# A change to a kernel

A Trainium2 kernel in Tile. Each change is traced through the code before it is run; then its result is given, and at the end why.

## The inputs

From the reference program:

~~~python
D_MODEL = 1024
BATCH = 1
SEQ = 1024
DEPTH = 1
CHUNK = 64
LEFT_CHUNKS = 8
BAND = (LEFT_CHUNKS + 1) * CHUNK
ATT_HEADS = 8
ATT_HEAD_DIM = 64
ATT_WIDTH = ATT_HEADS * ATT_HEAD_DIM
MAX_REL = 128
LRU_WIDTH = D_MODEL
LRU_BLOCKS = 16
LRU_BLOCK = LRU_WIDTH // LRU_BLOCKS
CONV_WIDTH = 4
LRU_C = 8.0
D_FF = 2816
N_SUB = 3
EPS = 1e-6
PROJ_SIZES = (ATT_WIDTH, ATT_WIDTH, ATT_WIDTH, LRU_WIDTH, LRU_WIDTH, D_MODEL, D_MODEL)
PROJ_WIDTH = sum(PROJ_SIZES)
kernel_name = "hybrid_chunked_attn_rglru_macaron_block"
_drawn_inputs = setup_inputs
def setup_inputs(seed: int = 0) -> dict:
    key = jax.random.key(seed)
    ks = jax.random.split(key, 24)
    L, D, F, W = DEPTH, D_MODEL, D_FF, LRU_WIDTH
    nrm = lambda k, shape, fan_in: jax.random.normal(k, shape, jnp.float32) * (fan_in ** -0.5)
    u = jax.random.uniform(ks[20], (L, W), jnp.float32, 0.9, 0.999)
    p = u ** (1.0 / LRU_C)
    lam = jnp.log(p) - jnp.log1p(-p)
    return {
        "x": jax.random.normal(ks[0], (BATCH, SEQ, D), jnp.float32),
        "c": jax.random.normal(ks[1], (BATCH, D), jnp.float32),
        "w_ada": nrm(ks[2], (L, D, N_SUB * 3 * D), D) * 0.5,
        "b_ada": 0.02 * jax.random.normal(ks[3], (L, N_SUB * 3 * D), jnp.float32),
        "norm_pre": 1.0 + 0.05 * jax.random.normal(ks[4], (L, N_SUB, D), jnp.float32),
        "norm_post": 1.0 + 0.05 * jax.random.normal(ks[5], (L, N_SUB, D), jnp.float32),
        "ffn1_w_gu": nrm(ks[6], (L, D, 2 * F), D),
        "ffn1_w_down": nrm(ks[7], (L, F, D), F),
        "w_in": nrm(ks[8], (L, D, PROJ_WIDTH), D),
        "rel_bias": 0.5 * jax.random.normal(ks[9], (L, ATT_HEADS, 2 * MAX_REL + 1), jnp.float32),
        "conv_w": nrm(ks[10], (L, CONV_WIDTH, W), CONV_WIDTH),
        "conv_b": 0.02 * jax.random.normal(ks[11], (L, W), jnp.float32),
        "lru_wa": nrm(ks[12], (L, LRU_BLOCKS, LRU_BLOCK, LRU_BLOCK), LRU_BLOCK),
        "lru_ba": 0.02 * jax.random.normal(ks[13], (L, W), jnp.float32),
        "lru_wx": nrm(ks[14], (L, LRU_BLOCKS, LRU_BLOCK, LRU_BLOCK), LRU_BLOCK),
        "lru_bx": 0.02 * jax.random.normal(ks[15], (L, W), jnp.float32),
        "lru_lambda": lam,
        "w_att_o": nrm(ks[16], (L, ATT_WIDTH, D), ATT_WIDTH),
        "w_rec_o": nrm(ks[17], (L, W, D), W),
        "w_out": nrm(ks[18], (L, D, D), D),
        "ffn2_w_gu": nrm(ks[19], (L, D, 2 * F), D),
        "ffn2_w_down": nrm(ks[21], (L, F, D), F),
    }
def setup_inputs(seed=0):
    import zlib
    import numpy as np
    out = dict(_drawn_inputs(seed))
    spreads = {}
    factors = {'norm_post': 3.156, 'rel_bias': 3.193, 'conv_b': 3.043, 'lru_ba': 26.935, 'lru_bx': 8.0}
    for name, (base, spread) in spreads.items():
        noise = np.random.default_rng([zlib.crc32(name.encode()), seed]).standard_normal(out[name].shape)
        drawn = base * np.exp(spread * noise) if base else spread * noise
        out[name] = __import__('jax').numpy.asarray(drawn.astype(out[name].dtype))
    for name, factor in factors.items():
        out[name] = (out[name] * factor).astype(out[name].dtype)
    return out
~~~

## The kernel

This version passes the check below. Parts that the changes do not touch are left out, as marked.

~~~python
from contextlib import ExitStack
from functools import partial
from types import SimpleNamespace
import concourse.bass as bass
import concourse.tile as tile
from concourse import mybir
from concourse.masks import make_identity
from concourse._compat import with_exitstack
F32 = mybir.dt.float32
F32R = mybir.dt.float32r
BF16 = mybir.dt.bfloat16
AF = mybir.ActivationFunctionType
# ... lines 13 to 19 left out
DRAM = bass.MemoryType.DRAM
P = 128
S = 1024
D = 1024
KB = D // P
SB = S // P
DFF = 2816
NF = DFF // P
HEADS = 8
HD = 64
AW = 512
EPS = 1e-6
NEG = -1e30
# ... lines 33 to 39 stand in the diff
DIRECT = {0: 4, 2: 3}
CHUNKS = (2, 4, 3, 3, 3, 4, 3)
@with_exitstack
def kernel_body(
    ctx: ExitStack,
    tc: tile.TileContext,
    x, c, w_ada, b_ada, norm_pre, norm_post, ffn1_w_gu, ffn1_w_down, w_in, rel_rows,
# ... lines 47 to 49 left out
):
# ... lines 51 to 54 left out
    w_in = w_in[0]
    cpool = ctx.enter_context(tc.tile_pool(name="cpool", bufs=1))
    hpool = ctx.enter_context(tc.tile_pool(name="hpool", bufs=16))
    wpool = ctx.enter_context(tc.tile_pool(name="wpool", bufs=4))
    pool = ctx.enter_context(tc.tile_pool(name="pool", bufs=1))
    dpool = ctx.enter_context(tc.tile_pool(name="dpool", bufs=1, space=DRAM))
    cnt = [0]
    tmp = [None]
    def nm(s):
        cnt[0] += 1
        return f"{s}_{cnt[0]}"
    def t4(name, dtype=F32, shape=(P, 1024)):
        return pool.tile(list(shape), dtype, tag="t4", bufs=22, name=nm(name))
    def tu(name, dtype=F32, shape=(P, 1024)):
        return tmp[0].tile(list(shape), dtype, tag="u", bufs=3, name=nm(name))
    def tv(name, shape=(P, 512)):
        return tmp[0].tile(list(shape), F32, tag="v", bufs=2, name=nm(name))
    def small(name, n=1):
# ... lines 73 to 80 stand in the diff
    nbank = [6]
    def bank(name):
        return ps[0].tile([P, 512], F32, tag="ps", bufs=nbank[0], name=nm(name))
    def trbank(name):
        return ps[0].tile([P, 512], F32, tag="tr", bufs=2, name=nm(name))
    colsA = cpool.tile([P, 104], F32, name="colsA")
    colsB = cpool.tile([P, 64], F32, name="colsB")
    def load_columns():
# ... lines 89 to 96 left out
        nc.tensor.transpose(pa[:, 8:104], rowsA[0:96, :], ident[0:96, 0:96])
        nc.vector.tensor_copy(colsA[:, 8:104], pa[:, 8:104])
        nc.vector.tensor_scalar(colsA[:, 16:24], colsA[:, 16:24], 1.0, None, op0=ALU.add)
    def load_columns_b():
        rowsB = tu("rowsB", shape=(P, P))
# ... lines 102 to 123 stand in the diff
            self.specs, self.ahead, self.got = specs, ahead, {}
            self.order = list(specs)
            self.n = 0
        def fetch(self, n):
            while self.n < min(n, len(self.order)):
                k = self.order[self.n]
                self.got[k] = self.specs[k]()
                self.n += 1
# ... lines 132 to 137 left out
    gtile = [None, None, None]
    def ada_acc(v, alloc):
        acc = alloc("acc")
        for k in range(KB):
            raw = wpool.tile([P, 1024], F32, tag="raw", bufs=3, name=nm("rawa"))
# ... lines 143 to 152 left out
        acc = None
        for acc in ada_acc(v, tu):
# ... lines 155 to 161 left out
        sub, kind = divmod(v, 3)
# ... lines 163 to 174 left out
        for half in range(2):
# ... lines 176 to 197 left out
    def ada_set(j, pc):
        col = slice(j, j + 1)
        nc.vector.scalar_tensor_tensor(
            acol[0][:, col], pc[:, 1:2], colsA[:, 16 + j : 17 + j], colsA[:, 80 + j : 81 + j], op0=ALU.add, op1=ALU.mult
        )
# ... lines 203 to 208 stand in the diff
        for acc in ada_acc(v, alloc):
            if acc is None:
                yield
        g = tmp[0].tile([P, D], F32, tag="gate", bufs=1, name=nm("gate"))
        gtile[sub] = g
        bb = tu("bb")
# ... lines 215 to 226 stand in the diff
        for _ in range(n):
            while bgq:
                try:
                    next(bgq[0])
                    break
                except StopIteration:
                    bgq.pop(0)
    def bg_flush():
        while bgq:
            bg()
    def rstd_of(src, eps):
        junk = tmp[0].tile([P, D], BF16, tag="junk", bufs=2, name=nm("junk"))
        r = small("rstd")
        nc.scalar.activation(junk, src, AF.Square, scale=D ** -0.5, accum_out=r)
        nc.gpsimd.tensor_scalar(r, r, eps, None, op0=ALU.add)
        nc.gpsimd.tensor_tensor(r, r, nhalf, op=ALU.pow)
        return r
    def new_h():
# ... lines 245 to 254 stand in the diff
        h32 = tv("h32")
        if on_act:
            nc.scalar.activation(h32, pt, AF.Identity, bias=sf, scale=sc)
# ... lines 258 to 271 stand in the diff
            self.y, self.r, self.r2, self.xr = {}, {}, {}, {}
            self.ready = []
        def fetch(self, sb):
            if sb < SB and sb not in self.xr:
                self.xr[sb] = tu("xr")
                nc.sync.dma_start(self.xr[sb], self.xin[sb * P : (sb + 1) * P, :])
# ... lines 278 to 292 stand in the diff
            xr, y = self.xr[sb], self.y[sb]
            nc.vector.scalar_tensor_tensor(xr, y, self.r.pop(sb), xr, op0=ALU.mult, op1=ALU.add)
            nc.sync.dma_start(self.xout[sb * P : (sb + 1) * P, :], xr)
            if self.make:
                self.r2[sb] = rstd_of(xr, EPS)
        def norm(self, sb):
            if sb not in self.r2:
                return
            if sb in NORM_ACT:
                nc.scalar.activation(self.y[sb], self.xr[sb], AF.Copy, scale=self.r2.pop(sb))
            else:
# ... lines 304 to 316 stand in the diff
                    self.update(SB - 2)
                    self.norm(SB - 3)
                if i == 2:
                    self.update(SB - 1)
                    self.norm(SB - 2)
                if i == 5:
                    self.norm(SB - 1)
            self.drain(KB)
        def push_last(self, sb, y, pd):
# ... lines 326 to 331 left out
                junk = tmp[0].tile([P, D], BF16, tag="junk", bufs=2, name=nm("junk"))
# ... lines 333 to 345 left out
        sl = slice(sh * 512, (sh + 1) * 512)
        wh, wl = w
# ... lines 348 to 351 left out
        dst = [bank("pj") for _ in shs]
# ... lines 353 to 356 left out
    ORDER = (5, 1, 4, 6, 2, 3, 7)
    LAST_ORDER = (1, 6, 5, 4, 3, 2, 7)
    def ffn(sub, w_gu, w_down, hh, hl, xin, xout):
        w_gu, w_down = w_gu[0], w_down[0]
        act_d = dpool.tile([DFF, S], F32, name=f"act{sub}")
        direct = DIRECT[sub]
        h1, h2 = slice(0, 512), slice(512, 1024)
        wts, raws, acc = {}, {}, {}
# ... lines 365 to 371 left out
        def load(fb, i):
# ... lines 373 to 378 left out
            elif fb == 1 and sub == 0:
                raw = tu("sr", F32, shape)
            else:
                raw = wpool.tile(shape, F32, tag="raw", bufs=3, name=nm("raw"))
            c0 = i * DFF + fb * P
            nc.sync.dma_start(raw, w_gu[:, c0 : c0 + P].rearrange("(k p) n -> p k n", p=P))
            raws[fb, i] = raw, spare
        def cut(fb, i):
            if (fb, i) not in raws:
                return
            raw, spare = raws.pop((fb, i))
            shape = [P, KB, P]
            if spare:
                hi, lo = t4("sh", F32R, shape), t4("sl", F32R, shape)
# ... lines 393 to 399 stand in the diff
                if k == 0:
                    acc[fb, sh, i] = bank("pj")
                mm3(acc[fb, sh, i], wts[fb, i], k, hh[k], hl[k], sh, k == 0, k == KB - 1)
        def finish(fb, sh, alloc=None):
            gate_mul(fb, sh, acc.pop((fb, sh, 0)), acc.pop((fb, sh, 1)), alloc or tv)
# ... lines 405 to 408 left out
        def fetch(n):
            for fb in range(n):
                for i in range(2):
                    load(fb, i)
# ... lines 413 to 434 stand in the diff
            nc.vector.tensor_tensor(hl[k][:, sl], dif[kk][:, sl], hh[k][:, sl].bitcast(F32), op=ALU.subtract)
        summing = sums()
        def sum_step(n=1):
            for _ in range(n):
                next(summing, None)
        def moving(i, kk):
# ... lines 441 to 446 left out
        def mix(fb, i):
            if fb >= NF:
                return
            g, u = raws[fb, 0][0], raws[fb, 1][0]
            a, b, c, e = g[:, :4], g[:, 4:], u[:, :4], u[:, 4:]
            src = {1: (a, e, ALU.add), 2: (c, e, ALU.add), 3: a, 4: e,
                   5: (a, b, ALU.add), 6: (c, a, ALU.subtract), 7: (b, e, ALU.subtract)}[i]
            if i not in (3, 4):
                p, q, op = src
                src = tv("wsum", shape=(P, 4, P))
                nc.gpsimd.tensor_tensor(src, p, q, op=op)
            tag = ("wh", "wl")[ORDER.index(i) % 2]
            t = wpool.tile([P, 2, 4, P], F32R, tag=tag, bufs=4, name=nm("wm"))
            nc.scalar.copy(t[:, 0], src)
            nc.vector.tensor_tensor(t[:, 1], src, t[:, 0].bitcast(F32), op=ALU.subtract)
            mixed[fb, i] = t
# ... lines 463 to 506 left out
        def head():
            for fb in range(2):
                for k in range(KB):
                    part(fb, 0, k)
                    yield
                finish(fb, 0)
            for fb in range(2):
                for k in range(KB):
                    part(fb, 1, k)
                    sum_step()
                finish(fb, 1)
        def up_phase(started):
# ... lines 519 to 521 left out
                    cut(fb, i)
            for i in range(2):
                load(direct, i)
            for fb in range(started, direct):
                for k in range(KB):
# ... lines 527 to 547 stand in the diff
                def after(i):
                    mix(fb + 1, i)
                    if fb == NF - 1 and i in (6, 5, 4, 3):
                        down_w(0, (6, 5, 4, 3).index(i))
                block(fb, ORDER if fb < NF - 1 else LAST_ORDER, after)
# ... lines 553 to 556 left out
        chunks, fb0 = [], 0
# ... lines 558 to 560 left out
        yacc = [None] * SB
        parts = {}
        def down_w(ci, n):
            if ci >= len(chunks) or n >= 2 * len(chunks[ci]):
                return
            fb, kind = chunks[ci][n // 2], n % 2
            raw = wpool.tile([P, 1024], F32, tag="raw", bufs=3, name=nm("rawd"))
            nc.sync.dma_start(raw, (act_d, w_down)[kind][fb * P : (fb + 1) * P, :])
            if kind == 0 and 0 < ci < len(chunks) - 1:
                hi, lo = (hpool.tile([P, 1024], F32R, tag="h", bufs=16, name=nm("ah")) for _ in range(2))
            elif kind == 1 and ci % 2 == 1:
                hi, lo = (wpool.tile([P, 1024], F32R, tag=t, bufs=4, name=nm("dh")) for t in ("wh", "wl"))
            else:
                hi, lo = t4("dh", F32R), t4("dl", F32R)
# ... lines 575 to 620 stand in the diff
                down_phase(make, next_phase)
        return SimpleNamespace(
            run=run, load=load, cut=cut, part=part, finish=finish, sum_step=sum_step,
            fetch_raw=fetch_raw, fetch=fetch, head=head,
        )
    C_Q, C_K, C_V, C_XR, C_YR, C_GA, C_GR = 0, 512, 1024, 1536, 2560, 3584, 4608
    lru = {}
    def lru_constants():
        lam = colsB[:, 56:64]
        def col(n):
            return cpool.tile([P, KB], F32, name=f"sp_{n}")
# ... lines 632 to 647 left out
        v.tensor_scalar(ax, lam, -1.0, 0.0, op0=ALU.mult, op1=ALU.max)
        v.scalar_tensor_tensor(pl, pl, 2.0, ax, op0=ALU.mult, op1=ALU.add)
        cp, cm, ha, hx = (col(n) for n in ("cp", "cm", "ha", "hx"))
        v.tensor_scalar(cp, pl, 4.0, None, op0=ALU.mult)
        v.tensor_scalar(cm, pl, -4.0, None, op0=ALU.mult)
# ... lines 653 to 658 stand in the diff
            raw = wpool.tile([P, 2, P], F32, tag="raw", bufs=3, name=nm("rawg"))
            nc.gpsimd.memset(raw, 0.0)
            for i, w in enumerate((lru_wa, lru_wx)):
                for j in range(2):
                    nc.sync.dma_start(raw[j * HD : (j + 1) * HD, i, j * HD : (j + 1) * HD], w[0, 2 * b + j])
            hi = wpool.tile([P, 2, P], F32R, tag="wh", bufs=4, name=nm("gh"))
            lo = wpool.tile([P, 2, P], F32R, tag="wl", bufs=4, name=nm("gl"))
# ... lines 666 to 687 left out
                l = tmp[0].tile([P, 512], F32R, tag="junk", bufs=2, name=nm("xcl"))
# ... lines 689 to 715 left out
        def scan(b, st):
# ... lines 717 to 728 left out
            rh, rl = t4("rh", F32R), t4("rl", F32R)
            nc.scalar.copy(rh, a)
            nc.vector.tensor_tensor(rl, a, rh.bitcast(F32), op=ALU.subtract)
            rec_h.append(rh)
            rec_l.append(rl)
# ... lines 734 to 742 stand in the diff
                specs["x", b + 2] = partial(prep_cols, w_in, C_XR + (b + 2) * P)
                specs["y", b + 2] = partial(prep_cols, w_in, C_YR + (b + 2) * P)
        specs.update(tail)
        wts = Weights(specs)
        def head():
            for b in range(2):
                d = [bank("pj"), bank("pj")]
                for k in range(KB):
# ... lines 751 to 758 stand in the diff
            for kind, part in (("x", xr_part), ("y", yr_part)):
                (pj,) = proj(wts.got[kind, 0], hh, hl, (1,))
                part(0, 1, pj, st[0])
            conv(0, st[0])
            for b in range(KB):
# ... lines 764 to 775 left out
        return SimpleNamespace(fetch=wts.fetch, head=head, rest=rest)
    def rec_specs():
        specs = {}
# ... lines 779 to 786 left out
    def rec_out_phase(hh, hl, rec_h, rec_l, wts, part):
        def gate(n):
# ... lines 789 to 792 left out
        nxt = gate(0)
        for n in range(KB):
            tg = nxt
            if n + 1 < KB:
                nxt = gate(n + 1)
            pr = proj(wts["ro", n], rec_h, rec_l)
            for sh in range(2):
# ... lines 800 to 805 stand in the diff
            tc.tile_pool(name="psM", bufs=1, space=PSUM) as psM,
            tc.tile_pool(name="psS", bufs=1, space=PSUM) as psS,
            tc.tile_pool(name="psT", bufs=1, space=PSUM) as psT,
            tc.tile_pool(name="psV", bufs=2, space=PSUM) as psV,
            tc.tile_pool(name="tmpB", bufs=1) as tmpB,
        ):
# ... lines 812 to 815 left out
            def v_w(half, i):
                c0 = C_V + half * 256
# ... lines 818 to 924 left out
            def window(qb):
                kb0 = max(0, qb - 4)
                return kb0, (qb - kb0 + 1)
# ... lines 928 to 964 left out
                pt = psT.tile([P, 1024], F32, tag="pt", name=nm("ptr"))
# ... lines 966 to 998 left out
            def filler(p):
                for kind, n in plan[p]:
                    if kind == "qk":
                        yield from qk(n, qkt)
                    elif kind == "v":
                        yield from vproj(n, vts)
                    else:
                        yield from g_att(n)
            def weight_of(p):
                return sum({"qk": 96.0, "v": 96.0, "ga": 48.0}[k] for k, _ in plan[p])
            with tc.manual_schedule(engines={PE_ENGINE}):
# ... lines 1010 to 1016 left out
                gen, credit, rate = None, 0.0, 0.0
                def fill(share):
                    nonlocal gen, credit
                    credit += share
                    while gen is not None and credit > 0:
                        try:
                            credit -= next(gen)
                        except StopIteration:
                            gen = None
                def drain():
                    nonlocal gen, credit
# ... lines 1028 to 1046 stand in the diff
                    prev = (u, probs_t(u, pe_next))
                    pe_next = pe_after
                    fill(share * 0.5)
                fill(LEFT * 0.4)
                values(*prev)
                drain()
# ... lines 1053 to 1056 left out
    def merge_phase(hh, hl, att_h, att_l, tg_dram, n_ga, part):
        mh, ml = [None] * KB, [None] * KB
        order = list(range(n_ga, KB)) + list(range(n_ga))
        specs = {}
# ... lines 1061 to 1068 left out
        wts = Weights(specs)
# ... lines 1070 to 1077 left out
        nxt = gate(order[0])
        for i, n in enumerate(order):
# ... lines 1080 to 1082 left out
            if i + 1 < KB:
                nxt = gate(order[i + 1])
            pa = proj(wts["ao", n], att_h, att_l, n=4)
            for sh in range(2):
                sl = slice(sh * 512, (sh + 1) * 512)
                nc.vector.scalar_tensor_tensor(tg[:, sl], tg[:, sl], 1.0, pa[sh], op0=ALU.add, op1=ALU.mult)
            nc.vector.scalar_tensor_tensor(tg, pr, 0.25, tg, op0=ALU.mult, op1=ALU.add)
            h, l = t4("mh", F32R), t4("ml", F32R)
# ... lines 1091 to 1098 stand in the diff
        wts = Weights({
            (sh, dh, kp): partial(
                prep,
                w_out[0, kp * 256 : (kp + 1) * 256, dh * 512 : (dh + 1) * 512].rearrange("(t p) n -> p t n", p=P),
                [P, 2, 512],
# ... lines 1104 to 1107 left out
        def mm(dst, sb, w, kp):
            wh, wl = w
            tk = slice(sb * P, (sb + 1) * P)
# ... lines 1111 to 1115 left out
        def put(sb, dh, po):
            if dh == 0:
                ys[sb] = t4("y")
            nc.scalar.copy(ys[sb][:, dh * 512 : (dh + 1) * 512], po)
# ... lines 1120 to 1130 left out
        with tc.manual_schedule(engines=CORE_ENGINES):
# ... lines 1132 to 1139 left out
            for sb in range(4, SB):
                po = bank("po")
                for kp in range(4):
                    mm(po, sb, w[kp], kp)
                    if sb > 4:
                        epi.drain(1)
# ... lines 1146 to 1158 left out
        acc4 = tmp[0].tile([P, 2, 2, 2, P], F32, tag="gate", bufs=1, name=nm("acc4"))
# ... lines 1160 to 1172 left out
        def norm_x(sb, on_act=False):
# ... lines 1174 to 1183 left out
        def h_act(sh, k, on_act=True):
# ... lines 1185 to 1195 left out
        for sb in range(4):
# ... lines 1197 to 1286 left out
        for fb in (1, 2):
# ... lines 1288 to 1292 left out
    def skew_bias_rows():
        for h in range(HEADS):
            row = rel_rows[h : h + 1, :]
            src = bass.AP(tensor=row.tensor, offset=row.offset, ap=[[0, P], [1, 767]])
            nc.sync.dma_start(relrep[h : h + 1, :].rearrange("o (r t) -> (o r) t", t=767), src)
    x1 = dpool.tile([S, D], F32, name="x1")
    x2 = dpool.tile([S, D], F32, name="x2")
    with tc.tile_pool(name="psA", bufs=1, space=PSUM) as psA, tc.tile_pool(name="tmpA", bufs=1) as tmpA:
        ps[0], tmp[0] = psA, tmpA
        with tc.manual_schedule(engines=ALL_ENGINES):
# ... lines 1303 to 1334 stand in the diff
        'w_out', 'ffn2_w_gu', 'ffn2_w_down']
_OUTS = [((1, 1024, 1024), 'float32')]
def _layout(inputs):
    import numpy as _np
    d = {k: _np.ascontiguousarray(v) for k, v in inputs.items()}
    rb = d.pop("rel_bias")[0]
# ... lines 1341 to 1343 left out
def kernel(**inputs):
# ... lines 1345 to 1352 left out
    for name in _INS:
        a = data[name]
        arrays[f"in_{name}_dram"] = a
        args.append(nc.dram_tensor(f"in_{name}_dram", a.shape, _mybir.dt.from_np(a.dtype), kind="ExternalInput").ap())
    for i, (shape, dtype) in enumerate(_OUTS):
        dt = _mybir.dt.from_np(_np.dtype(dtype))
        args.append(nc.dram_tensor(f"out_{i}_dram", shape, dt, kind="ExternalOutput").ap())
# ... lines 1360 to 1364 left out
~~~

## The check

Each version is built for the chip and then run in the instruction-level simulator with its race detector on. The run must end, and the outputs must be finite and agree with the reference within bounds. A version can fail by a data race, a semaphore race, a deadlock, NaN or inf, wrong values, a read of memory that it has not written, or a refusal by the build. The simulator fills memory that was never written with NaN and refuses most reads of bytes that still belong to an earlier tile. Tile gives a tile its slot at its first write; tiles of one tag take their slots in the order in which the code first writes them, while other ready work may be reordered; a deadlock over slots is found when the kernel is built.

## Change 1, to the kernel above

~~~diff
--- before.py
+++ after.py
@@ -33,7 +33,9 @@
 HEAD_WAIT = 8
 YG_DVE = ()
 LATE = 6
-SHARE = (5, 5, 5, 5, 5)
+FIRST_NEEDS = (1,) * 8
+L_WAIT = 11
+SHARE = (3, 4, 4, 5, 5)
 LEFT = 40.0
 GATES = (2, 0, 2, 4)
 NORM_ACT = ()
@@ -73,8 +75,9 @@
         return cpool.tile([P, n], F32, tag=f"small{n}", bufs=12 if n == 1 else 2, name=nm(name))
     ident = cpool.tile([P, P], F32, name="ident")
     make_identity(nc, ident)
-    ones = cpool.tile([P, P], F32, name="ones")
-    nc.vector.memset(ones, 1.0)
+    ones_r = cpool.tile([P, P], F32R, name="ones_r")
+    nc.vector.tensor_scalar(ones_r, ident, 0.0, 1.0, op0=ALU.mult, op1=ALU.add)
+    ones = ones_r.bitcast(F32)
     nhalf = cpool.tile([P, 1], F32, name="nhalf")
     nc.vector.memset(nhalf, -0.5)
     ps = [None]
@@ -102,22 +105,27 @@
         nc.scalar.dma_start(rowsB[0:32, :], conv_w.rearrange("o j (k p) -> (o j k) p", p=P))
         for i, v in enumerate((conv_b, lru_ba, lru_bx, lru_lambda)):
             nc.scalar.dma_start(rowsB[32 + 8 * i : 40 + 8 * i, :], v.rearrange("o (k p) -> (o k) p", p=P))
+        yield
         pb = trbank("pb")
         nc.tensor.transpose(pb[:, 0:64], rowsB[0:64, :], ident[0:64, 0:64])
         nc.vector.tensor_copy(colsB, pb[:, 0:64])
+        yield
     def split(raw, hi, lo, eng=None):
         nc.scalar.copy(hi, raw)
         (eng or nc.vector).tensor_tensor(lo, raw, hi.bitcast(F32), op=ALU.subtract)
-    def prep(src, shape, eng=None):
+    def prep(src, shape, eng=None, spare=False):
         raw = wpool.tile(shape, F32, tag="raw", bufs=3, name=nm("raw"))
         nc.sync.dma_start(raw, src)
-        hi = wpool.tile(shape, F32R, tag="wh", bufs=4, name=nm("wh"))
-        lo = wpool.tile(shape, F32R, tag="wl", bufs=4, name=nm("wl"))
+        if spare:
+            hi, lo = t4("wh", F32R, shape), t4("wl", F32R, shape)
+        else:
+            hi = wpool.tile(shape, F32R, tag="wh", bufs=4, name=nm("wh"))
+            lo = wpool.tile(shape, F32R, tag="wl", bufs=4, name=nm("wl"))
         split(raw, hi, lo, eng)
         return hi, lo
-    def prep_cols(w, c0, rows=D, eng=None):
+    def prep_cols(w, c0, rows=D, eng=None, spare=False):
         return prep(
-            w[:, c0 : c0 + P].rearrange("(k p) n -> p k n", p=P), [P, rows // P, P], eng
+            w[:, c0 : c0 + P].rearrange("(k p) n -> p k n", p=P), [P, rows // P, P], eng, spare
         )
     class Weights:
         def __init__(self, specs, ahead=2):
@@ -203,6 +211,10 @@
         nc.vector.tensor_tensor(scol[0][:, col], pc[:, 0:1], colsA[:, 8 + j : 9 + j], op=ALU.add)
     def brow(src_row):
         return bass.AP(tensor=src_row.tensor, offset=src_row.offset, ap=[[0, P], [1, D]])
+    gate_d = {sub: dpool.tile([P, D], F32, name=f"gate{sub}") for sub in (1, 2)}
+    def load_gate(sub):
+        gtile[sub] = tmp[0].tile([P, D], F32, tag="gate", bufs=1, name=nm("gate"))
+        nc.sync.dma_start(gtile[sub], gate_d[sub])
     def ada_gate(sub, res_w, alloc=tu):
         v = sub * 3 + 2
         acc = None
@@ -215,12 +227,18 @@
         nc.sync.dma_start(bb, brow(b_ada[0, v * D : (v + 1) * D]))
         for h in range(2):
             sl = slice(h * 512, (h + 1) * 512)
+            ah, al = (tmp[0].tile([P, 512], F32R, tag="junk", bufs=2, name=nm("acch")) for _ in range(2))
+            split(acc[:, sl], ah, al)
+            yield
             pg = trbank("pg")
-            nc.tensor.matmul(pg, ones, acc[:, sl], start=True, stop=True)
+            nc.tensor.matmul(pg, ones_r, ah, start=True, stop=False)
+            nc.tensor.matmul(pg, ones_r, al, start=False, stop=True)
             nc.vector.tensor_tensor(g[:, sl], pg, bb[:, sl], op=ALU.add)
         bb2 = tu("bb2")
         nc.sync.dma_start(bb2, brow(norm_post[0, sub]))
         nc.vector.scalar_tensor_tensor(g, g, res_w, bb2, op0=ALU.mult, op1=ALU.mult)
+        if sub in gate_d:
+            nc.sync.dma_start(gate_d[sub], g)
         yield
     bgq = []
     def bg(n=1):
@@ -245,10 +263,10 @@
         hh = [hpool.tile([P, S], F32R, tag="h", bufs=16, name=nm("hh")) for _ in range(KB)]
         hl = [hpool.tile([P, S], F32R, tag="h", bufs=16, name=nm("hl")) for _ in range(KB)]
         return hh, hl
-    def lo_h(sh, k, h32, hh, hl):
+    def lo_h(sh, k, h32, hh, hl, eng=None):
         sl = slice(sh * 512, (sh + 1) * 512)
-        nc.vector.tensor_tensor(hl[k][:, sl], h32, hh[k][:, sl].bitcast(F32), op=ALU.subtract)
-    def evac_h(sub, sh, k, pt, hh, hl, on_act, with_lo=True):
+        (eng or nc.vector).tensor_tensor(hl[k][:, sl], h32, hh[k][:, sl].bitcast(F32), op=ALU.subtract)
+    def evac_h(sub, sh, k, pt, hh, hl, on_act, with_lo=True, eng=None):
         sl = slice(sh * 512, (sh + 1) * 512)
         sc, sf = acol[sub][:, k : k + 1], scol[sub][:, k : k + 1]
         nc.scalar.activation(hh[k][:, sl], pt, AF.Identity, bias=sf, scale=sc)
@@ -258,14 +276,14 @@
         else:
             nc.vector.tensor_scalar(h32, pt, sc, sf, op0=ALU.mult, op1=ALU.add)
         if with_lo:
-            lo_h(sh, k, h32, hh, hl)
+            lo_h(sh, k, h32, hh, hl, eng)
         return h32
-    def make_h(sub, sh, xhs, hh, hl, ks=range(KB), on_act=(1, 0)):
+    def make_h(sub, sh, xhs, hh, hl, ks=range(KB), on_act=(1, 0), eng=None):
         for k in ks:
             pt = trbank("pt")
             for i in range(4):
                 nc.tensor.transpose(pt[:, i * P : (i + 1) * P], xhs[i][:, k * P : (k + 1) * P], ident)
-            evac_h(sub, sh, k, pt, hh, hl, on_act[k % 2])
+            evac_h(sub, sh, k, pt, hh, hl, on_act[k % 2], eng=eng)
     class Epilogue:
         def __init__(self, sub, xin, xout, eps, make):
             self.sub, self.xin, self.xout, self.eps, self.make = sub, xin, xout, eps, make
@@ -278,15 +296,17 @@
         def push(self, sb, y):
             if sb == SB - 1:
                 self.drain(2)
+            self.put(sb, y)
+            self.norm(sb - 3)
+            if sb < LATE:
+                self.update(sb - 1)
+            self.fetch(sb + 1)
+        def put(self, sb, y):
             self.fetch(sb)
             self.y[sb] = y
             self.r[sb] = rstd_of(y, self.eps)
             eng = nc.vector if sb in YG_DVE or sb == SB - 1 else nc.gpsimd
             eng.tensor_tensor(y, y, gtile[self.sub], op=ALU.mult)
-            self.norm(sb - 3)
-            if sb < LATE or not self.make:
-                self.update(sb - 1)
-            self.fetch(sb + 1)
         def update(self, sb):
             if sb not in self.r:
                 return
@@ -304,13 +324,13 @@
                 nc.vector.tensor_scalar(self.y[sb], self.xr[sb], self.r2.pop(sb), None, op0=ALU.mult)
             if sb % 4 == 3:
                 self.ready += [(sb // 4, k) for k in range(KB)]
-        def drain(self, n):
+        def drain(self, n, **kw):
             for _ in range(min(n, len(self.ready))):
                 half, k = self.ready.pop(0)
-                self.make(half, [self.y[half * 4 + i] for i in range(4)], (k,))
-        def finish(self, head):
+                self.make(half, [self.y[half * 4 + i] for i in range(4)], (k,), **kw)
+        def finish(self, head, wait=HEAD_WAIT):
             for i, _ in enumerate(head):
-                if i >= HEAD_WAIT or (self.ready and self.ready[0][0] == 0):
+                if i >= wait or (self.ready and self.ready[0][0] == 0):
                     self.drain(1)
                 if i == 0:
                     self.update(SB - 3)
@@ -393,7 +413,7 @@
             else:
                 hi = wpool.tile(shape, F32R, tag="wh", bufs=4, name=nm("wh"))
                 lo = wpool.tile(shape, F32R, tag="wl", bufs=4, name=nm("wl"))
-            split(raw, hi, lo, nc.gpsimd if fb < direct and sub == 0 else nc.vector)
+            split(raw, hi, lo, nc.gpsimd if fb < direct and sub == 0 or fb == 1 else nc.vector)
             wts[fb, i] = hi, lo
         def part(fb, sh, k):
             for i in range(2):
@@ -413,22 +433,40 @@
                     cut(fb, i)
         hs, dif = {}, {}
         def sums():
+            recon = {}
+            def whole(kk):
+                if kk < 4:
+                    recon[kk] = top, bot = t4("top"), t4("bot")
+                    for dst, k in ((top, kk), (bot, kk + 4)):
+                        nc.gpsimd.tensor_tensor(dst, hh[k].bitcast(F32), hl[k].bitcast(F32), op=ALU.add)
+            whole(0)
+            yield
             for kk in range(4):
-                top, bot = t4("top"), t4("bot")
-                for dst, k in ((top, kk), (bot, kk + 4)):
-                    nc.gpsimd.tensor_tensor(dst, hh[k].bitcast(F32), hl[k].bitcast(F32), op=ALU.add)
+                top, bot = recon.pop(kk)
+                pairs = {1: (top[:, h1], bot[:, h2]), 6: (top[:, h1], top[:, h2]), 7: (bot[:, h1], bot[:, h2])}
+                s32 = {}
+                def add(i):
+                    s32[i] = tv("hsum")
+                    nc.vector.tensor_tensor(s32[i], *pairs[i], op=ALU.add)
+                    hs[i, kk] = t4("hs", F32R, (P, 2, 512))
+                    nc.scalar.copy(hs[i, kk][:, 0], s32[i])
+                def low(i):
+                    t = hs[i, kk]
+                    nc.vector.tensor_tensor(t[:, 1], s32.pop(i), t[:, 0].bitcast(F32), op=ALU.subtract)
+                add(1)
+                whole(kk + 1)
+                add(6)
                 yield
-                for i, (p, q) in {1: (top[:, h1], bot[:, h2]), 6: (top[:, h1], top[:, h2]), 7: (bot[:, h1], bot[:, h2])}.items():
-                    s = tv("hsum")
-                    nc.vector.tensor_tensor(s, p, q, op=ALU.add)
-                    t = t4("hs", F32R, (P, 2, 512))
-                    nc.scalar.copy(t[:, 0], s)
-                    nc.vector.tensor_tensor(t[:, 1], s, t[:, 0].bitcast(F32), op=ALU.subtract)
-                    hs[i, kk] = t
-                    yield
+                low(1)
+                add(7)
+                yield
+                low(6)
                 nc.vector.tensor_tensor(bot[:, h1], bot[:, h1], top[:, h1], op=ALU.subtract)
+                yield
+                low(7)
                 nc.vector.tensor_tensor(bot[:, h2], top[:, h2], bot[:, h2], op=ALU.subtract)
                 dif[kk] = bot
+                yield
         def differences(kk, half):
             k, sl = (kk + 4, h1) if half == 0 else (kk, h2)
             nc.scalar.copy(hh[k][:, sl], dif[kk][:, sl])
@@ -527,21 +565,29 @@
                     part(fb, 0, k)
                     sum_step()
                 finish(fb, 0)
-            sum_step(100)
-            rest = list(ORDER)
+            def first_needs():
+                sum_step(100)
+                for kk in range(4):
+                    differences(kk, 0)
+                    yield
+                    mix(direct, ORDER[kk])
+                    yield
+                for kk in range(4):
+                    differences(kk, 1)
+                    yield
+                for i in ORDER[4:]:
+                    mix(direct, i)
+                    yield
+            needs = first_needs()
             for fb in range(started, direct):
                 for k in range(KB):
                     part(fb, 1, k)
-                    if fb == direct - 1:
-                        if k % 2 == 0:
-                            differences(k // 2, 0)
-                        else:
-                            mix(direct, rest.pop(0))
+                    if fb == direct - 1 and k < len(FIRST_NEEDS):
+                        for _ in range(FIRST_NEEDS[k]):
+                            next(needs)
                 finish(fb, 1)
-            for kk in range(4):
-                differences(kk, 1)
-            while rest:
-                mix(direct, rest.pop(0))
+            for _ in needs:
+                pass
             load(direct + 1, 0)
             load(direct + 1, 1)
             for fb in range(direct, NF):
@@ -575,46 +621,66 @@
             split(raw, hi, lo, nc.gpsimd if kind else nc.vector)
             parts[ci, n] = hi, lo
         def down_phase(make, ahead):
-            for ci, fbs in enumerate(chunks):
-                last = ci == len(chunks) - 1
-                if last:
+            epi = Epilogue(sub, xin, xout, EPS, make)
+            end = len(chunks) - 1
+            half = SB // 2
+            steps = [(ci, sb) for ci in range(end - 1) for sb in range(SB)]
+            for sbs in (range(half), range(half, SB)):
+                steps += [(ci, sb) for ci in (end - 1, end) for sb in sbs]
+            last_steps = {
+                (end, 1): ((0,), (), 0), (end, 2): ((1,), (), 0), (end, 3): ((2,), (0,), 0),
+                (end - 1, 4): ((3,), (1,), 0), (end - 1, 5): ((), (2, 3), 0), (end - 1, 6): ((), (), 2),
+                (end - 1, 7): ((), (), 2), (end, 4): ((), (), 2), (end, 5): ((4,), (), 2),
+                (end, 6): ((5,), (4,), 0), (end, 7): ((6,), (5,), KB),
+            }
+            for ci, sb in steps:
+                n = len(chunks[ci])
+                ops = [parts[ci, j] for j in range(2 * n)]
+                if (ci, sb) == (end, 0):
                     bg_flush()
-                epi = Epilogue(sub, xin, xout, EPS, make)
-                ops = [parts.pop((ci, n)) for n in range(2 * len(fbs))]
-                n = len(fbs)
-                for sb in range(SB):
-                    tk = slice(sb * P, (sb + 1) * P)
-                    pd = [bank("pd"), bank("pd")]
-                    tail = last and sb == SB - 1 and make is None
-                    for hs_ in ((0,), (1,)) if tail else ((0, 1),):
-                        for i in range(n):
-                            (ah, al), (wh, wl) = ops[2 * i], ops[2 * i + 1]
-                            for j, (a_, w_) in enumerate(((ah, wh), (ah, wl), (al, wh))):
-                                for h in hs_:
-                                    nc.tensor.matmul(
-                                        pd[h], a_[:, tk], w_[:, h * 512 : (h + 1) * 512],
-                                        start=(i == 0 and j == 0), stop=(i == n - 1 and j == 2),
-                                    )
-                    if tail:
-                        epi.push_last(sb, yacc[sb], pd)
-                        return
+                tk = slice(sb * P, (sb + 1) * P)
+                pd = [bank("pd"), bank("pd")]
+                tail = ci == end and sb == SB - 1 and make is None
+                for hs_ in ((0,), (1,)) if tail else ((0, 1),):
+                    for i in range(n):
+                        (ah, al), (wh, wl) = ops[2 * i], ops[2 * i + 1]
+                        for j, (a_, w_) in enumerate(((ah, wh), (ah, wl), (al, wh))):
+                            for h in hs_:
+                                nc.tensor.matmul(
+                                    pd[h], a_[:, tk], w_[:, h * 512 : (h + 1) * 512],
+                                    start=(i == 0 and j == 0), stop=(i == n - 1 and j == 2),
+                                )
+                if tail:
+                    epi.push_last(sb, yacc[sb], pd)
+                    return
+                if ci == 0:
+                    yacc[sb] = t4("yacc")
+                for h, sl in enumerate((h1, h2)):
                     if ci == 0:
-                        yacc[sb] = t4("yacc")
-                    for h, sl in enumerate((h1, h2)):
-                        if ci == 0:
-                            nc.scalar.copy(yacc[sb][:, sl], pd[h])
-                        else:
-                            nc.vector.tensor_tensor(yacc[sb][:, sl], yacc[sb][:, sl], pd[h], op=ALU.add)
-                    if last:
-                        epi.push(sb, yacc[sb])
-                        if ahead and sb in (0, 3):
-                            ahead.fetch(1 + sb // 3)
+                        nc.scalar.copy(yacc[sb][:, sl], pd[h])
                     else:
-                        down_w(ci + 1, sb)
-                        if ci > 0:
-                            bg(1)
-                if ahead and last:
-                    epi.finish(ahead.head())
+                        nc.vector.tensor_tensor(yacc[sb][:, sl], yacc[sb][:, sl], pd[h], op=ALU.add)
+                if ci == end:
+                    epi.put(sb, yacc[sb])
+                updates, norms, n_out = last_steps.get((ci, sb), ((), (), 0))
+                for i in norms:
+                    epi.norm(i)
+                for i in updates:
+                    epi.update(i)
+                epi.drain(n_out, on_act=(1, 1), eng=nc.gpsimd if ci < end else None)
+                if ci == end:
+                    epi.fetch(sb + 1)
+                    if ahead and sb in (4, 5, 6):
+                        ahead.fetch(sb - 2)
+                elif ci < end - 1 or sb < half:
+                    for j in (sb,) if ci < end - 1 else (2 * sb, 2 * sb + 1):
+                        down_w(ci + 1, j)
+                    if ci > 0:
+                        bg(1)
+                elif ahead and sb == 5:
+                    ahead.fetch(1)
+            if ahead:
+                epi.finish(ahead.head(), L_WAIT)
         def run(make, next_phase=None, started=0):
             with tc.manual_schedule(engines=CORE_ENGINES):
                 up_phase(started)
@@ -653,6 +719,10 @@
         v.tensor_scalar(ha, colsB[:, 40:48], 0.5, None, op0=ALU.mult)
         v.tensor_scalar(hx, colsB[:, 48:56], 0.5, None, op0=ALU.mult)
         lru.update(cp=cp, cm=cm, ha=ha, hx=hx)
+    def mixer_constants():
+        yield from load_columns_b()
+        lru_constants()
+        yield
     def lru_phase(hh, hl, tail):
         rec_h, rec_l = [], []
         def gate_w(b):
@@ -734,9 +804,8 @@
         st = [dict() for _ in range(KB)]
         specs = {}
         for b in range(2):
-            eng = nc.gpsimd if b else None
-            specs["x", b] = partial(prep_cols, w_in, C_XR + b * P, eng=eng)
-            specs["y", b] = partial(prep_cols, w_in, C_YR + b * P, eng=eng)
+            specs["x", b] = partial(prep_cols, w_in, C_XR + b * P, spare=b == 0)
+            specs["y", b] = partial(prep_cols, w_in, C_YR + b * P, eng=nc.gpsimd if b else None)
         for b in range(KB):
             specs["g", b] = partial(gate_w, b)
             if b + 2 < KB:
@@ -751,8 +820,6 @@
                     for i, kind in enumerate("xy"):
                         mm3(d[i], wts.got[kind, b], k, hh[k], hl[k], 0, k == 0, k == KB - 1)
                     yield
-                    if b == 0 and k in (3, 5):
-                        wts.fetch(3 + k // 4)
                 xr_part(b, 0, d[0], st[b])
                 yr_part(b, 0, d[1], st[b])
         def rest():
@@ -800,6 +867,8 @@
                 sl = slice(sh * 512, (sh + 1) * 512)
                 nc.vector.scalar_tensor_tensor(tg[:, sl], tg[:, sl], 1.0, pr[sh], op0=ALU.add, op1=ALU.mult)
             nc.sync.dma_start(part[n * P : (n + 1) * P, :], tg)
+            bg(3)
+        bg_flush()
     def att_phase(hh, hl, wts0, tg_dram, n_ga):
         att_h, att_l = [], []
         with (
@@ -1028,19 +1097,21 @@
                     while gen is not None:
                         fill(1.0)
                     credit = 0.0
+                def begin(p):
+                    nonlocal gen, rate
+                    gen = filler(p)
+                    tot = sum(SHARE[window(b)[1] - 1] for b in range(SB)) * 2 - SHARE[4]
+                    rate = (weight_of(p) - (LEFT if p == 3 else 0.0)) / tot
+                begin(0)
                 for i, u in enumerate(units):
-                    p, h, qb = u
-                    if h == 0 and qb == 0:
-                        drain()
-                        gen = filler(p)
-                        tot = sum(SHARE[window(b)[1] - 1] for b in range(SB)) * 2 - SHARE[4]
-                        rate = (weight_of(p) - (LEFT if p == 3 else 0.0)) / tot
-                    share = rate * SHARE[window(qb)[1] - 1]
+                    share = rate * SHARE[window(u[2])[1] - 1]
                     if i + 1 < len(units):
                         n = units[i + 1]
                         if n[1] == 0 and n[2] == 0:
                             drain()
                         pe_after = scores(n)
+                        if n[1] == 0 and n[2] == 0:
+                            begin(n[0])
                     fill(share * 0.5)
                     if prev is not None:
                         values(*prev)
@@ -1091,8 +1162,6 @@
             nc.scalar.copy(h, tg)
             nc.vector.tensor_tensor(l, tg, h.bitcast(F32), op=ALU.subtract)
             mh[n], ml[n] = h, l
-            bg(3)
-        bg_flush()
         return mh, ml
     def out_phase(mh, ml, xin, xout, make, ahead):
         epi = Epilogue(1, xin, xout, 4 * EPS, make)
@@ -1303,32 +1372,31 @@
             hh, hl = new_h()
             f1 = ffn(0, ffn1_w_gu, ffn1_w_down, hh, hl, x, out if upto == 1 else x1)
             startup(f1, hh, hl)
-        load_columns_b()
-        lru_constants()
         skew_bias_rows()
-        bgq.extend([ada_cols(6), ada_cols(7), ada_gate(0, 0.5), ada_cols(3), ada_cols(4)])
+        bgq.extend([mixer_constants(), ada_cols(6), ada_cols(7), ada_gate(0, 0.5), ada_cols(3), ada_cols(4)])
         if upto == 1:
             f1.run(None, None, 3)
             return
         nxt = new_h()
         lru_run = lru_phase(*nxt, rec_specs())
-        f1.run(lambda sh, xhs, ks: make_h(1, sh, xhs, *nxt, ks), lru_run, 3)
+        f1.run(lambda sh, xhs, ks, **kw: make_h(1, sh, xhs, *nxt, ks, **kw), lru_run, 3)
         hh, hl = nxt
         rec_h, rec_l, wts = lru_run.rest()
         part = dpool.tile([D, S], F32, name="part")
         tg_dram = dpool.tile([D, S], F32, name="tg_dram")
+        bgq.extend([ada_gate(1, 1.0), ada_gate(2, 0.5)])
         rec_out_phase(hh, hl, rec_h, rec_l, wts, part)
     n_ga = sum(GATES)
     att_h, att_l = att_phase(hh, hl, wts, tg_dram, n_ga)
     with tc.tile_pool(name="psB", bufs=1, space=PSUM) as psB, tc.tile_pool(name="tmpC", bufs=1) as tmpC:
         ps[0], tmp[0] = psB, tmpC
         nbank[0] = 6
-        bgq.append(ada_gate(1, 1.0, t4))
+        load_gate(1)
         mh, ml = merge_phase(hh, hl, att_h, att_l, tg_dram, n_ga, part)
         nxt = new_h()
         f2 = ffn(2, ffn2_w_gu, ffn2_w_down, *nxt, x2, out)
         out_phase(mh, ml, x1, x2, lambda sh, xhs, ks: make_h(2, sh, xhs, *nxt, ks), f2)
-        bgq.append(ada_gate(2, 0.5))
+        load_gate(2)
         f2.run(None, None, 2)
 _INS = ['x', 'c', 'w_ada', 'b_ada', 'norm_pre', 'norm_post', 'ffn1_w_gu', 'ffn1_w_down', 'w_in', 'rel_rows',
         'conv_w', 'conv_b', 'lru_wa', 'lru_ba', 'lru_wx', 'lru_bx', 'lru_lambda', 'w_att_o', 'w_rec_o',
~~~

### Trace

1. The diff, hunk by hunk.
 - Constants: `FIRST_NEEDS`, `L_WAIT = 11`, a new `SHARE`.
 - `ones` becomes the F32 view of `ones_r`.
 - `load_columns_b` becomes a generator. `prep` may use t4 slots (`spare`).
 - `gate_d` in DRAM, `load_gate`. `ada_gate` splits `acc` into two "junk" tiles and runs two F32R matmuls.
 - `lo_h`/`evac_h`/`make_h` take `eng`. `Epilogue.put` is cut out of `push`; `finish` takes a wait.
 - `cut` uses GpSimd for fb 1. `sums` is pipelined (tags t4 and v). `first_needs` is added.
 - `down_phase` interleaves the last two chunks.
 - `mixer_constants` joins bgq. The specs of x0 and x1 change, and the head fetches go.
 - `rec_out_phase` runs bg. Attention uses `begin`. Merge drops bg; the top level uses `load_gate`.

2. `ones_r`: `ident * 0.0 + 1.0`, with ident wholly written by `make_identity` just before, so 1.0 everywhere and no NaN source. The F32R output comes from a VectorE write. Legal.

3. `ada_gate` and junk. Junk was [P, 1024] BF16 = 2048 B; [P, 512] F32R is 2048 B. ah and al take both slots and then the generator yields. Can `rstd_of` ask for junk in that window and block ScalarE before the freeing matmul is issued? In f1 its callers sit in `epi.put`/`update`, first at (end,0), and `if (ci, sb) == (end, 0): bg_flush()` has finished the gate. In `rec_out_phase` the printed lines use no junk. At half 1, ah waits for half 0's matmuls, already issued. `start=True, stop=False` then `start=False, stop=True` in one bank is a proper group by the Trainium skill's PSUM page. The hi/lo sum preserves precision.

4. Gates through DRAM. The writer is `nc.sync.dma_start(gate_d[sub], g)` inside the generator, and `rec_out_phase` ends with `bg_flush()`, so both writes are traced before `load_gate(1)` and `load_gate(2)`. The names gate1 and gate2 are distinct. "gate" has one slot per pool: g of sub 2 waits for sub 1's store; `load_gate(2)` follows `out_phase`, whose puts read gtile[1]. Live u tiles per gate are acc, bb, bb2: three, with acc finished before bb2. Whether the `gate(n)` of `rec_out_phase` also uses u is left out.

5. `mixer_constants`. rowsB rows 0..31 and 32..63 are all loaded before the transpose of `rowsB[0:64, :]`. Is `lru` filled before use? The head runs after `bg_flush`; whether `lru_phase` reads it while being constructed lies in omitted lines. The printed part of that function only defines closures before `specs`.

6. `down_phase` order. CHUNKS gives end = 6: chunks 0..4 over all sb, then 5 on sb 0..3, 6 on 0..3, 5 on 4..7, 6 on 4..7. Every yacc[sb] receives chunks 0..6 once. Loads: during chunk 5, sb 0..3 call `down_w(6, 0..7)`; 6 and 7 return as chunk 6 has n < 6. Thus `parts[6, 0..5]` exist at (6,0).

7. t4 slots at the end of f1: yacc 8, chunk 6 3*2*2 = 12, spare x0 2: exactly 22. Is chunk 4's group of six still alive? Its last matmul precedes chunk 5, and chunk 6 loads only in chunk 5. Fits.

8. h slots. Chunk 5 holds 4*2 = 8 until (5,7). Drains at (5,6) and (5,7) make two k each, hh and hl: 8 slots. Total 16 of 16. The next drain, (6,4), is after chunk 5's last matmul. Then (6,5) completes half 0 for k 0..7, before `ahead.head()`.

9. xr slots, bufs=3. At (6,2), `fetch(3)` is the fourth tile and waits for `norm(0)`, issued at (6,3). Does anything before that norm need a later SP DMA? `put(3)` touches y and the gate only; r2[0] came from `update(0)` at (6,1); chunk 6 operands are loaded. No cycle. `fetch(4)` at (6,3) waits for `norm(1)` at (5,4), likewise before any use of xr[4]. `update(3)` at (5,4) needs xr[3], whose release was at (6,3). Norms 2, 3 at (5,5) make half 0 ready before (5,6). Later: update 4, 5, 6 at (6,5), (6,6), (6,7), norms 4, 5 one step behind; `finish` repeats are no-ops through `if sb not in self.r`/`self.r2`, then does update 7 and norms 6, 7.

10. Finish with wait 11: the head yields 16 times, drains 11..15 take five, and `self.drain(KB)` takes the rest; the lru head reads half 0 only. `out_phase` keeps HEAD_WAIT = 8: trips 8..15 drain all eight before the ffn head reads half 1. The f1 lambda accepts `**kw`; out_phase passes none. In f2 `make` is None, `ready` stays empty, updates reach 5 at (6,6), as before `push_last`.

11. Weights: fetches 1 at (5,5), 2, 3, 4 at (6,4), (6,5), (6,6): x0, y0, x1, y1, the four the head reads. wh holds y0, x1, y1 after chunk 5 frees its four. GpSimd `lo_h` reads h32 and hh in SBUF, never PSUM.

12. `sums` and tag v, bufs=2. `add(1)`, `add(6)` hold both slots across a yield; after s steps the live count is 0, 2, 2, 1 for s mod 4 = 1, 2, 3, 0. Could `finish`'s `tv` tile then wait for a `low` issued later on VectorE? In f2 the head finishes at s = 8 and 16: one live, one slot free. At `finish(2, 0)` all 17 steps are done. So one tile fits; `gate_mul`'s count and startup's stepping are left out. t4 peak: 12 hs + 4 bot + 1 top = 17, as in the old form. bot is overwritten only after `add(7)` has read it.

13. `first_needs`: 15 items, eight consumed at k 0..7: differences(kk, 0) alternating with four mixes, the old order. They write h1 columns of hh[4..7], while `part(fb, 1, k)` reads h2. differences(kk, 1) come after the last part. `sum_step(100)` runs before the first overwrite.

14. Attention: `begin(p+1)` follows `drain()` and `scores(n)`, so all phase-p scores are issued before the new filler writes. Outstanding values of phase p could hold v tiles; their buffers are left out. SHARE index `window(b)[1] - 1` is 0..4. The final `drain()` completes p = 3.

15. Weighing. The nearest limits are 22 of 22 t4, 16 of 16 h and the v slots. The riskiest new access is the early `make_h` into nxt while chunk 5 lives; it is closed by the drain counts `(end - 1, 6): ((), (), 2)` and `(end - 1, 7): ((), (), 2)`, which stop at eight. Nothing printed leads to a failure; a slot deadlock in unseen lines would be the next candidate. The forecast is a pass.

Verdict before the run: it passes the check (chance of passing: 77 in 100).

### Result

The version passed the check.

## Why change 1 passed

A near version deadlocked:

~~~text
DeadlockException: Deadlock detected!
Tile xr_2965_17090 (needed by I-17091, InstDMACopy from kernel.py::287) is waiting for a slot of tag 'u' of pool 'tmpC' (bufs=3); all of that tag's slots are held by acc_2373_13330, bb2_2590_14744, bb_2543_14452.
Tile wsum_2549_14474 (needed by I-14475, InstTensorTensor from kernel.py::469) is waiting for a slot of tag 'v' of pool 'tmpC' (bufs=2); all of that tag's slots are held by acch_2544_14454, acch_2545_14455.
Tile raw_2609_14880 (needed by I-14881, InstDMACopy from kernel.py::396) is waiting for a slot of tag 'raw' of pool 'wpool' (bufs=3); all of that tag's slots are held by raw_2540_14447, raw_2564_14591, raw_2587_14736.
[cut]
~~~

From that version to this one (the hunks that bear on the fault; 7 others are left out):

~~~diff
--- before.py
+++ after.py
@@ -210,4 +212,8 @@
     def brow(src_row):
         return bass.AP(tensor=src_row.tensor, offset=src_row.offset, ap=[[0, P], [1, D]])
+    gate_d = {sub: dpool.tile([P, D], F32, name=f"gate{sub}") for sub in (1, 2)}
+    def load_gate(sub):
+        gtile[sub] = tmp[0].tile([P, D], F32, tag="gate", bufs=1, name=nm("gate"))
+        nc.sync.dma_start(gtile[sub], gate_d[sub])
     def ada_gate(sub, res_w, alloc=tu):
         v = sub * 3 + 2
@@ -222,5 +228,5 @@
         for h in range(2):
             sl = slice(h * 512, (h + 1) * 512)
-            ah, al = (tmp[0].tile([P, 512], F32R, tag="v", bufs=2, name=nm("acch")) for _ in range(2))
+            ah, al = (tmp[0].tile([P, 512], F32R, tag="junk", bufs=2, name=nm("acch")) for _ in range(2))
             split(acc[:, sl], ah, al)
             yield
@@ -232,4 +238,6 @@
         nc.sync.dma_start(bb2, brow(norm_post[0, sub]))
         nc.vector.scalar_tensor_tensor(g, g, res_w, bb2, op0=ALU.mult, op1=ALU.mult)
+        if sub in gate_d:
+            nc.sync.dma_start(gate_d[sub], g)
         yield
     bgq = []
@@ -838,4 +868,6 @@
                 nc.vector.scalar_tensor_tensor(tg[:, sl], tg[:, sl], 1.0, pr[sh], op0=ALU.add, op1=ALU.mult)
             nc.sync.dma_start(part[n * P : (n + 1) * P, :], tg)
+            bg(3)
+        bg_flush()
     def att_phase(hh, hl, wts0, tg_dram, n_ga):
         att_h, att_l = [], []
@@ -1129,6 +1163,4 @@
             nc.vector.tensor_tensor(l, tg, h.bitcast(F32), op=ALU.subtract)
             mh[n], ml[n] = h, l
-            bg(3)
-        bg_flush()
         return mh, ml
     def out_phase(mh, ml, xin, xout, make, ahead):
@@ -1355,4 +1385,5 @@
         part = dpool.tile([D, S], F32, name="part")
         tg_dram = dpool.tile([D, S], F32, name="tg_dram")
+        bgq.extend([ada_gate(1, 1.0), ada_gate(2, 0.5)])
         rec_out_phase(hh, hl, rec_h, rec_l, wts, part)
     n_ga = sum(GATES)
@@ -1361,10 +1392,10 @@
         ps[0], tmp[0] = psB, tmpC
         nbank[0] = 6
-        bgq.append(ada_gate(1, 1.0, t4))
+        load_gate(1)
         mh, ml = merge_phase(hh, hl, att_h, att_l, tg_dram, n_ga, part)
         nxt = new_h()
         f2 = ffn(2, ffn2_w_gu, ffn2_w_down, *nxt, x2, out)
         out_phase(mh, ml, x1, x2, lambda sh, xhs, ks: make_h(2, sh, xhs, *nxt, ks), f2)
-        bgq.append(ada_gate(2, 0.5))
+        load_gate(2)
         f2.run(None, None, 2)
 _INS = ['x', 'c', 'w_ada', 'b_ada', 'norm_pre', 'norm_post', 'ffn1_w_gu', 'ffn1_w_down', 'w_in', 'rel_rows',
~~~

The weakest place is a background generator pausing while it holds every slot of a tag that foreground work also needs. `ada_gate` writes ah and al, both slots, then yields; the matmuls that release them come on a later step.

In the near version those tiles carried `tag="v", bufs=2`, and `bgq.append(ada_gate(2, 0.5))` ran the gate inside `f2.run`. There `mix` asks for `tv("wsum", ...)`. The message shows it: wsum_2549 waits for tag 'v' of tmpC, held by acch_2544 and acch_2545. Likely the cycle closes through the fixed engine order: block matmuls that wait for VectorE work ordered behind the readers of wsum stand before the `pg` matmuls that free acch. The xr and raw waits are likely consequences; the u slots are held by acc, bb and bb2.

This version is protected twice. ah and al use `tag="junk"`, which `mix` never asks for and whose printed users in `f1.run` (`rstd_of`) first come after `bg_flush()` at `(end, 0)`. Gates 1 and 2 now finish in `rec_out_phase`, ending with `bg_flush()`, and return through `load_gate`, so no gate generator is pending in f2. The wait and the tiles that hold the slots come from the message; that their release is ordered behind the wait is inferred, since the lines of `block` and the `bg` call of the up phase are left out. The near version yields no program, so nothing reaches a chip.

The trace in hindsight. The forecast was right. Step 3 decided it: it asked whether both junk slots can be held across the yield while other issued work needs one, and closed that with `bg_flush()` at `(end, 0)`. Step 4 closed the second half, the move of gates 1 and 2. Recounted: 22 t4 slots (8 + 12 + 2), 16 h slots (8 + 8), 17 sum steps, 15 first-need items. Steps 4, 5, 12 and 14 left doubts on omitted lines: the u tag in `gate(n)`, when `lru` is read, the v count of `gate_mul` and startup, the attention buffers. The pass settles these for the checker, though not which line closes each.

To carry over. When a background generator yields while holding every slot of a tag, check that no foreground tile of that tag can be requested, on an engine in fixed order, before the step that issues the releasing reads; also check in which phases the generator is still queued.
